# A change to a kernel

A Trainium2 kernel in Tile. Each change is traced through the code before it is run; then its result is given, and at the end why.

## The inputs

From the reference program:

~~~python
D_MODEL = 1024
BATCH = 1
SEQ = 256
DEPTH = 2
N_MEM = 256
MLSTM_HEADS = 4
MLSTM_HEAD_DIM = D_MODEL // 16
MLSTM_WIDTH = MLSTM_HEADS * MLSTM_HEAD_DIM
MLSTM_CHUNK = 64
MLSTM_CONV = 4
CONF_CHANNELS = D_MODEL // 4
CONF_KERNEL = 31
FOX_HEADS = 8
FOX_HEAD_DIM = D_MODEL // 16
FOX_WIDTH = FOX_HEADS * FOX_HEAD_DIM
FOX_BLOCK = 128
MIX_WIDTH = MLSTM_WIDTH + CONF_CHANNELS + FOX_WIDTH
XATTN_HEADS = 4
XATTN_HEAD_DIM = D_MODEL // 8
XATTN_WIDTH = XATTN_HEADS * XATTN_HEAD_DIM
D_FF = ((8 * D_MODEL // 3) + 255) // 256 * 256
N_EXPERTS = 8
TOP_K = 2
EXPERT_FF = D_FF
N_DENSE_LAYERS = (DEPTH + 1) // 2
N_MOE_LAYERS = DEPTH // 2
EPS = 1e-6
IN_SPLITS = (2 * MLSTM_WIDTH, MLSTM_WIDTH, MLSTM_WIDTH, MLSTM_HEADS, MLSTM_HEADS,
             2 * CONF_CHANNELS, FOX_WIDTH, FOX_WIDTH, FOX_WIDTH, FOX_HEADS)
IN_WIDTH = sum(IN_SPLITS)
IN_SPLIT_IDX = tuple(int(i) for i in np.cumsum(IN_SPLITS)[:-1])
kernel_name = "hybrid_mlstm_conformer_fox_moe_block"
~~~

The reference program's inputs, by name, type and shape:

~~~text
x: float32 [1, 256, 1024]
mem: float32 [1, 256, 1024]
norm_mix_w: float32 [2, 1024]
w_in: float32 [2, 1024, 3088]
mlstm_conv_w: float32 [2, 4, 512]
mlstm_conv_b: float32 [2, 512]
mlstm_b_i: float32 [2, 4]
mlstm_b_f: float32 [2, 4]
mlstm_norm_w: float32 [2, 256]
conf_conv_w: float32 [2, 31, 256]
conf_conv_b: float32 [2, 256]
conf_ln_w: float32 [2, 256]
conf_ln_b: float32 [2, 256]
fox_b_f: float32 [2, 8]
w_out: float32 [2, 1024, 1024]
norm_xattn_w: float32 [2, 1024]
norm_mem_w: float32 [2, 1024]
xattn_w_q: float32 [2, 1024, 512]
xattn_w_kv: float32 [2, 1024, 1024]
xattn_w_o: float32 [2, 512, 1024]
norm_ffn_w: float32 [2, 1024]
ffn_w_gate: float32 [1, 1024, 2816]
ffn_w_up: float32 [1, 1024, 2816]
ffn_w_down: float32 [1, 2816, 1024]
router_w: float32 [1, 1024, 8]
moe_w_gate: float32 [1, 8, 1024, 2816]
moe_w_up: float32 [1, 8, 1024, 2816]
moe_w_down: float32 [1, 8, 2816, 1024]
norm_final_w: float32 [1024]
~~~

## The kernel

This version passes the check below. Parts that the changes do not touch are left out, as marked.

~~~python
from contextlib import ExitStack, nullcontext
from itertools import chain, cycle, islice, repeat
import concourse.bass as bass
import concourse.tile as tile
from concourse import mybir
F32 = mybir.dt.float32
F32R = mybir.dt.float32r
BF16 = mybir.dt.bfloat16
I32 = mybir.dt.int32
AF = mybir.ActivationFunctionType
ALU = mybir.AluOpType
AX = mybir.AxisListType
PSUM = bass.MemoryType.PSUM
P = 128
T = 256
NT = T // P
D = 1024
KD = D // P
DEPTH = 2
FF = 2816
NFC = FF // 256
E = 8
EPS = 1e-6
NEG = -1e30
MAGIC = 1597463007.0
NSP = 132
NORMS = {"mix": 90, "xattn": 98, "mem": 106, "ffn": 114}
WOUT = (2, 3, 1, 0)
SEQ = ("ffmffcmf", "mcmmmcm")
TAPS = (4, 2)
# ... lines 31 to 37 stand in the diff
NSHORT = 4
PLACES = (None, 0, 4, 1, 5, 2, 6, 3)
GROUPS = ((0,), (1, 2), (3, 4), (5, 6), (7,))
KEEP = 20
def run(gen):
    for _ in gen:
        pass
def order(pattern, **gens):
    for c in pattern:
        yield from islice(gens[c], 1)
class Norm:
    pass
class Halves:
    def __init__(self, *tiles):
        self.tiles = tiles
    def __getitem__(self, at):
        p, s = at
        h = s.start // 1024
        return self.tiles[h][p, s.start - h * 1024:s.stop - h * 1024]
class Trunk:
# ... lines 58 to 65 stand in the diff
        self.build()
    def weight_order(self):
        a, o = self.a, []
        rows = lambda w, j: w[j * 256:(j + 1) * 256, :].rearrange("(k p) n -> p k n", p=P)
        xk = lambda l, j: (("xk", l, j), a["xk"][l, j])
        for l in range(DEPTH):
# ... lines 72 to 80 left out
            o += [(("out", l, j), rows(a["w_out"][l], j)) for j in WOUT]
# ... lines 82 to 85 left out
            o += [(("xo", l, j), rows(a["xattn_w_o"][l], j)) for j in range(2)]
            if l == 0:
                o += [xk(l + 1, 0)]
            if l % 2 == 0:
                m = l // 2
                gu = [(("gu", l, fc, k), a["ffn_gu"][m, fc, k]) for fc in range(NFC) for k in range(2)]
                dn = [(("dn", l, fc), rows(a["ffn_w_down"][m], fc)) for fc in range(NFC)]
            else:
                m = l // 2
# ... lines 95 to 101 stand in the diff
                o += dn[:1] + gu[:2]
                dn, gu = dn[1:], gu[2:]
            if l % 2 == 0:
                o += [xk(l + 1, 1)]
        return o
    def expert_gu(self, m, q, fc, hf):
        gu = self.a["moe_gu"]
        if q == 0:
            return gu[m, E - 1, fc, hf]
        return lambda: gu[m, bass.ds(self.ids[PLACES[q]], 1), fc, hf].rearrange("o p n -> p (o n)")
    def expert_dn(self, m, q, fc):
        dn = self.a["moe_w_down"]
        if q == 0:
            return dn[m, E - 1, fc * 256:(fc + 1) * 256, :].rearrange("(k p) n -> p k n", p=P)
        return lambda: dn[m, bass.ds(self.ids[PLACES[q]], 1), fc * 256:(fc + 1) * 256, :].rearrange(
            "o (k p) n -> p (o k) n", p=P)
    def load(self, src):
        src = src() if callable(src) else src
        slot = self.free.pop(0)
        st = slot()
# ... lines 122 to 131 stand in the diff
            for c in range(0, 1024, self.cut):
                s = slice(q * 1024 + c, q * 1024 + c + self.cut)
                with tc.issue_after(self.hold.ins) if self.hold else nullcontext():
                    nc.vector.tensor_tensor(wl[:, s], st[:, s], wh[:, s].bitcast(F32), op=ALU.subtract)
        self.free.append(slot)
        return wh, wl
    def spare(self):
        tile = self.big("wsp", F32, (P, 2048))
        self.free.append(lambda: tile)
        return self.free[-1]
    def stage(self):
        while self.free and self.nload < len(self.order):
            if self.free[0] is self.kept and self.nload >= len(self.order) - KEEP:
                self.free.pop(0)
                continue
            self.loaded.append(self.load(self.order[self.nload][1]))
            self.nload += 1
    def ahead(self, splits):
        while self.nsplit < min(splits, len(self.order)):
            self.stage()
            self.ready[self.order[self.nsplit][0]] = self.halve(*self.loaded.pop(0))
            self.nsplit += 1
        self.stage()
    def w(self, *key):
        assert self.order[self.nused][0] == key, (self.order[self.nused][0], key)
# ... lines 157 to 162 stand in the diff
        const = self.const = pool("const", 1)
        self.wst = pool("wst", STAGES[0])
# ... lines 165 to 171 stand in the diff
        self.nr = pool("nr", 2)
        self.prm = const.tile([P, DEPTH, NSP], F32, name="prm")
        nc.sync.dma_start(self.prm, a["prm"].rearrange("l p n -> p l n"))
        x = self.x = const.tile([P, NT, D], F32, name="x")
        for i in range(NT):
            nc.sync.dma_start(x[:, i, :], a["x"][0, i * P:(i + 1) * P, :])
        self.onesb = const.tile([P, P], BF16, name="onesb")
        nc.gpsimd.memset(self.onesb, 1.0)
        self.warm(WARM[0])
        with tc.tile_pool(name="mid", bufs=1) as self.md, tc.tile_pool(name="wkb", bufs=2) as self.wb:
            with tc.tile_pool(name="tmp", bufs=1) as tmp:
# ... lines 183 to 186 left out
                self.ident = const.tile([P, P], F32, name="ident")
                nc.vector.tensor_scalar(self.ident, jf, 0.0, None, op0=ALU.is_equal)
                self.identb = self.md.tile([P, P], BF16, name="identb")
                nc.vector.tensor_copy(self.identb, self.ident)
# ... lines 191 to 196 left out
                self.ones = const.tile([P, P], F32, name="ones")
                nc.vector.memset(self.ones, 1.0)
# ... lines 199 to 207 left out
                nc.vector.scalar_tensor_tensor(s2, sf, 0.0, s1, op0=ALU.is_equal, op1=ALU.add)
# ... lines 209 to 212 left out
                self.slots = const.tile([P, P], BF16, name="slots")
                nc.vector.tensor_copy(self.slots, sl)
# ... lines 215 to 218 left out
                self.before = const.tile([P, E, E], F32, name="before")
# ... lines 220 to 222 left out
            with tc.manual_schedule(engines={mybir.EngineType.Activation, mybir.EngineType.DVE}):
# ... lines 224 to 226 left out
                for i, b in blocks:
                    self.turn(self.norm, x[:, i, :], i, b)
                self.warm(WARM[1])
                self.ahead(1)
                for q in blocks[2:]:
                    square(*q)
                self.diagonals(self.norm)
                self.ahead(2)
            for l in range(DEPTH):
                self.mixer(l)
                self.xattn(l)
# ... lines 238 to 246 stand in the diff
            self.moe(0, 1)
    def warm(self, n):
        if n:
            ps = self.psum(name="wm")
            for _ in range(n):
                self.nc.tensor.matmul(ps[:, 0:P], self.onesb, self.onesb, start=True, stop=True)
    def paced(self):
        return self.tc.issue_after(self.mark.ins) if self.mark is not None else nullcontext()
    def urgent(self):
        return self.tc.high_priority(URGENT)
    def weave(self, main, fill, gap):
        main, fill = iter(main), iter(fill)
        while True:
            with self.urgent():
                if next(main, None) is None:
                    return
            t = 0.0
            while t < gap:
                c = next(fill, None)
                if c is None:
                    break
                t += c
    def psum(self, shape=(P, 512), name="ps"):
        return self.ps.tile(list(shape), F32, name=name, tag="ps")
    def big(self, name, dt=F32R, shape=(P, KD, T)):
        return self.t8.tile(list(shape), dt, name=name, tag="t8")
    def m4(self, name, shape):
        return self.md.tile(list(shape), F32, name=name, tag="m4", bufs=5)
    def m2(self, name, shape, dt=F32):
        return self.md.tile(list(shape), dt, name=name, tag="m2", bufs=6)
    def b2(self, name, shape, dt=F32):
        return self.wb.tile(list(shape), dt, name=name, tag="b2", bufs=6)
    def b1(self, name, shape, dt=F32):
        return self.wb.tile(list(shape), dt, name=name, tag="b1", bufs=6)
    def pick(self, h):
        return self.sel[:, h:h + 1].to_broadcast([P, P])
    def mm3(self, out, lh, ll, rh, rl, start, stop):
        nc = self.nc
        nc.tensor.matmul(out, ll, rh, start=start, stop=False)
        nc.tensor.matmul(out, lh, rl, start=False, stop=False)
        nc.tensor.matmul(out, lh, rh, start=False, stop=stop)
    def split(self, hi, lo, src, scale=None):
        self.split_hi(hi, src, scale)
        self.split_lo(hi, lo, src, scale)
    def split_hi(self, hi, src, scale=1.0):
        return self.nc.scalar.activation(hi, src, AF.Copy, scale=1.0 if scale is None else scale)
    def split_lo(self, hi, lo, src, scale=None):
        if scale is None:
            self.nc.vector.tensor_tensor(lo, src, hi.bitcast(F32), op=ALU.subtract)
        else:
            self.nc.vector.scalar_tensor_tensor(lo, src, scale, hi.bitcast(F32), op0=ALU.mult, op1=ALU.subtract)
# ... lines 298 to 305 left out
        for _ in range(3):
# ... lines 307 to 312 left out
        self.nc.scalar.activation(junk, src, AF.Square, scale=1.0 / 32, accum_out=ss)
# ... lines 314 to 323 left out
    def turn(self, n, src, i, b):
        nc = self.nc
        ps = self.psum((P, 4, P), "hnt")
        for k in range(4):
            nc.tensor.transpose(ps[:, k, :], src[:, b * 512 + k * P:b * 512 + (k + 1) * P], self.ident)
        parts = [(slice(None), b * 4 + k, slice(i * P, (i + 1) * P)) for k in range(4)]
        for k, o in enumerate(parts):
            self.turned = self.split_hi(n.h[0][o], ps[:, k, :], n.w[:, o[1]:o[1] + 1])
        for k, o in enumerate(parts):
            self.split_lo(n.h[0][o], n.h[1][o], ps[:, k, :], n.w[:, o[1]:o[1] + 1])
# ... lines 334 to 339 left out
    def diagonals(self, n):
        n.dg = [self.nr.tile([P, P], F32, name="ndg") for _ in range(NT)]
        for i, dg in enumerate(n.dg):
            self.nc.vector.tensor_scalar(dg, self.ident, self.columns(n)[:, i:i + 1], None, op0=ALU.mult)
        return n.dg
    def rows(self, n):
        if n.row is None:
            ps = self.psum(name="nrow")
            n.row = n.keep.tile([P, T], F32, name="nrow")
            for i, dg in enumerate(n.dg or self.diagonals(n)):
                self.nc.tensor.matmul(ps[:, i * P:(i + 1) * P], self.ones, dg, start=True, stop=True)
            self.nc.scalar.activation(n.row, ps[:, 0:T], AF.Copy)
        return n.row
    def both(self, n):
# ... lines 354 to 382 left out
    def scaled(self, n, dst, j, sc=None):
        def post(ps):
            o = dst[:, 2 * j:2 * j + 2, :]
            if sc is None:
                self.mark = self.nc.vector.tensor_tensor(o, ps, self.both(n), op=ALU.mult)
            else:
                self.mark = self.nc.vector.scalar_tensor_tensor(o, ps, sc, self.both(n), op0=ALU.mult, op1=ALU.mult)
# ... lines 390 to 394 left out
    def fm(self, key, hT, post):
        wh, wl = self.w(*key)
        ps = self.psum((P, 2, T), "fm")
        for b in range(2):
            for k in range(KD):
                fs = slice((b * KD + k) * P, (b * KD + k + 1) * P)
# ... lines 401 to 405 left out
    def tm(self, keys, hT, post):
        ps = [self.psum(name="tm") for _ in range(NT)]
        for hf in range(2):
            wh, wl = self.w(*keys[hf])
            for i in range(NT):
                ts = slice(i * P, (i + 1) * P)
                for k in range(4):
                    c = hf * 4 + k
                    fs = slice(k * 512, (k + 1) * 512)
# ... lines 415 to 420 left out
        ps = [[self.psum(name="pr") for _ in range(2)] for _ in range(NT)]
        nk = len(keys)
        def part(i, j, w):
            ts = slice(i * P, (i + 1) * P)
            for n in range(2):
                for k in range(2):
                    c = chunks[j] + k
                    fs = slice(k * 1024 + n * 512, k * 1024 + (n + 1) * 512)
                    self.mm3(ps[i][n], cT[0][:, c, ts], cT[1][:, c, ts], w[0][:, fs], w[1][:, fs],
                             j == 0 and k == 0, j == nk - 1 and k == 1)
                    yield 0.65
                if j == nk - 1:
                    self.flush(norm)
                    self.residual(i, n, ps[i][n], norm)
# ... lines 435 to 443 left out
        xs = self.x[:, i, n * 512:(n + 1) * 512]
# ... lines 445 to 464 left out
        nc.scalar.activation(lf, lf, AF.Exp, scale=-1.0)
# ... lines 466 to 479 left out
        for dst, src, n, f in ((self.ahl, ar, 12, 1.0), (self.nhl, mr, 4, -1.0)):
# ... lines 481 to 490 left out
        ps = self.psum(name="gc")
# ... lines 492 to 498 left out
        st = {}
# ... lines 500 to 520 left out
        def turn(h):
            pe, n = st[h]
            pt = self.psum(name="pt")
            for b in range(n // P):
                nc.tensor.transpose(pt[:, b * P:(b + 1) * P], pe[:, b * P:(b + 1) * P], self.ident)
            pT = self.b2("pT", (P, n))
            nc.scalar.activation(pT, pt[:, 0:n], AF.Copy)
            st[h] = pT
# ... lines 529 to 541 left out
        po, made = {}, {}
# ... lines 543 to 604 left out
        dg = [self.b1("dg", (P, P)) for _ in range(NT)]
# ... lines 606 to 684 left out
        prm = self.prm[:, l, :]
# ... lines 686 to 692 left out
        norm = self.norm
# ... lines 694 to 701 left out
            def post(ps):
                ag = self.b2("ag", (P, 2, T))
                nc.vector.tensor_tensor(ag, ps, self.both(norm), op=ALU.mult)
                sg = self.b1("sg", (P, T))
                nc.scalar.activation(sg, ag[:, 1, :], AF.Tanh, scale=0.5)
                nc.vector.scalar_tensor_tensor(u[:, j, 30:], sg, 1.0, ag[:, 0, :], op0=ALU.add, op1=ALU.mult)
            return post
        def conv(j):
            def post(ps):
                for b in range(2):
                    c = 2 * j + b
                    pad = self.b1("pad", (P, 3 + T))
                    nc.gpsimd.memset(pad[:, 0:3], 0.0)
                    nc.vector.tensor_tensor(pad[:, 3:], ps[:, b, :], self.rows(norm), op=ALU.mult)
                    cv = self.b1("cv", (P, T))
                    nc.vector.tensor_scalar(cv, pad[:, 3:], mw[:, c, 3:4], mb[:, c:c + 1], op0=ALU.mult, op1=ALU.add)
                    for t in range(3):
                        nc.vector.scalar_tensor_tensor(cv, pad[:, t:t + T], mw[:, c, t:t + 1], cv,
                                                       op0=ALU.mult, op1=ALU.add)
                    th = self.b1("th", (P, T))
                    nc.scalar.activation(th, cv, AF.Tanh, scale=0.5)
                    nc.vector.scalar_tensor_tensor(qk[:, c, :], th, 1.0, cv, op0=ALU.add, op1=ALU.mult)
# ... lines 724 to 749 left out
        nc.vector.tensor_scalar(hcol, self.columns(norm), 0.5, None, op0=ALU.mult)
# ... lines 751 to 764 left out
        self.norm = self.begin("xattn", l)
# ... lines 766 to 768 left out
        mid = self.xk(l, 0) if l == 0 else iter(())
        run(taps)
        norm = self.conf_norm(cat, hc, lw, lb)
        self.weave(order(SEQ[0], f=attn, m=heads, c=norm), mid, 0.8)
        run(mid)
        self.weave(order(SEQ[1], c=norm, m=heads), islice(wout, 16), 0.8)
        run(wout)
    def xattn(self, l):
# ... lines 777 to 780 left out
        norm = self.norm
# ... lines 782 to 799 left out
        steps = self.attend(4, scores, values, 4)
# ... lines 801 to 808 left out
        self.norm = self.begin("ffn", l)
# ... lines 810 to 814 left out
    def dense(self, j, l):
        nc = self.nc
        self.router = self.router_weights(0)
        norm = self.norm
# ... lines 819 to 822 left out
        self.norm = after = self.begin("mix", l + 1)
        ps = [[self.psum(name="fd") for _ in range(2)] for _ in range(NT)]
        def down(fc, hh, hl):
            wh, wl = self.w("dn", l, fc)
            for i in range(NT):
                ts = slice(i * P, (i + 1) * P)
                for n in range(2):
                    for k in range(2):
                        fs = slice(k * 1024 + n * 512, k * 1024 + (n + 1) * 512)
                        self.mm3(ps[i][n], hh[:, k, ts], hl[:, k, ts], wh[:, fs], wl[:, fs],
                                 fc == 0 and k == 0, fc == NFC - 1 and k == 1)
                    if fc == NFC - 1:
                        self.flush(after)
                        self.residual(i, n, ps[i][n], after)
        todo = []
        for fc in range(NFC):
            hid = [self.b2(f"hid{s}", (P, 2, T), F32R) for s in "hl"]
            for k in range(2):
                def post(gu):
                    g = self.m2("g", (P, 2, T))
                    nc.vector.tensor_tensor(g, gu, self.both(norm), op=ALU.mult)
                    s = self.b1("fs", (P, T))
                    nc.scalar.activation(s, g[:, 0, :], AF.Silu)
                    nc.vector.tensor_tensor(s, s, g[:, 1, :], op=ALU.mult)
                    self.split(hid[0][:, k, :], hid[1][:, k, :], s)
# ... lines 848 to 858 left out
    def route(self, hT, fill):
# ... lines 860 to 870 left out
        g1, g2 = [self.wb.tile([P, 256], F32, name="es")[:, 0:NT * E * E].rearrange("p (i e f) -> p i e f", i=NT, e=E)
                  for _ in range(2)]
# ... lines 873 to 890 left out
        pos = md.tile([P, NT, E], F32, name="pos")
# ... lines 892 to 894 left out
    def sort(self, pos, gates, pp):
# ... lines 896 to 899 left out
        space = lambda n: self.wb.tile([P, 256], F32, name="es")[:, 0:n * F * F]
# ... lines 901 to 936 left out
        self.ids = [nc.values_load(ids[0:1, r:r + 1], engines=[mybir.EngineType.SP], min_val=0, max_val=F - 1)
                    for r in range(F)]
        return *out, cap, mxi
    def moe(self, j, l):
        tc, nc, a, md, wb, sm = self.tc, self.nc, self.a, self.md, self.wb, self.sm
        hm = [md.tile([P, NT, D], F32R, name=f"hm{s}") for s in "hl"]
        norm = self.norm
        twice = md.tile([P, 2, C], BF16, name="twice")
        eye = md.tile([P, C], F32, name="eye")
        xs = md.tile([P, 2 * KD * C], F32R, name="xs")
        def halves(i, n):
            s = slice(n * 512, (n + 1) * 512)
            self.split(hm[0][:, i, s], hm[1][:, i, s], self.x[:, i, s])
        with tc.manual_schedule(engines={mybir.EngineType.DVE}), self.urgent():
            self.flush(norm)
            halves(0, 0)
            halves(0, 1)
            halves(1, 0)
            lg, pos, sel, pp = self.route(norm.h, lambda: halves(1, 1))
        self.split_ahead = 2
        self.cut = CUT[1]
        rms = norm.keep.tile([P, NT], F32, name="ncol")
        def gather(lists, xg):
            oh = lists[0][0]
            lo = C if lists[0][1] else 0
            w = len(lists) * P - lo
            ohs = oh.rearrange("p i n s -> p i (n s)")
# ... lines 964 to 992 stand in the diff
                if q:
                    q.pop(0)()
        def drain():
            while turns or downs or adds:
                behind()
        def later(step):
            downs.append(step)
            if len(downs) == 1:
                downs.insert(0, lambda: None)
        def evacuate(ps, oh, gate):
            y = []
            po = self.psum(name="eo")
            for i in range(NT):
                nc.tensor.transpose(po[:, i * P:(i + 1) * P], oh[:, i, :].bitcast(F32), self.ident)
            oT = wb.tile([P, T], F32R, name="oT", bufs=1)
            nc.vector.tensor_copy(oT, po[:, 0:T])
            for n in range(2):
                yh = wb.tile([P, 512], F32R, name="yh")
                yl = wb.tile([P, 512], F32R, name="yl")
                self.split(yh, yl, ps[n])
                y.append((yh, yl))
            adds.append(lambda: None)
            for i in range(NT):
                adds.append(lambda i=i: scatter(i, oT, y, gate))
        def scatter(i, oT, y, gate):
            ts = slice(i * P, (i + 1) * P)
            for n in range(2):
                pz = self.psum(name="ez")
                nc.tensor.matmul(pz, oT[:, ts], y[n][1], start=True, stop=False)
# ... lines 1022 to 1028 stand in the diff
                for k in range(2):
                    nc.tensor.transpose(pt[:, k, :], s[:, k * P:(k + 1) * P], self.ident)
                hh = wb.tile([P, 2, P], F32R, name="ehh", bufs=3)
                hl = wb.tile([P, 2, P], F32R, name="ehl", bufs=3)
                self.split(hh, hl, pt)
                later(lambda: down(fc, hh, hl))
            def down(fc, hh, hl):
                wh, wl = dn(fc)
                for n in range(2):
                    for k in range(2):
                        fs = slice(k * 1024 + n * 512, k * 1024 + (n + 1) * 512)
                        self.mm3(ps[n], hh[:, k, :], hl[:, k, :], wh[:, fs], wl[:, fs],
                                 fc == 0 and k == 0, fc == NFC - 1 and k == 1)
                if fc == NFC - 1:
                    evacuate(ps, oh, gate)
            for fc in range(NFC):
                pg = self.psum(name="eg")
                for hf in range(2):
                    wh, wl = gu(fc, hf)
                    for k in range(4):
# ... lines 1049 to 1122 stand in the diff
        nc.vector.tensor_tensor(nm, nm, rms, op=ALU.mult)
        for i in range(NT):
            nc.scalar.activation(gates[:, i, :], lg[:, i, :], AF.Exp, bias=nm[:, i:i + 1], scale=rms[:, i:i + 1])
        nc.vector.tensor_tensor(gates, gates, sel, op=ALU.mult)
        su = md.tile([P, NT], F32, name="esum")
        nc.vector.tensor_reduce(su, gates, axis=AX.X, op=ALU.add)
        nc.vector.reciprocal(su, su)
        nc.vector.tensor_tensor(gates, gates, su[:, :, None].to_broadcast([P, NT, E]), op=ALU.mult)
# ... lines 1131 to 1157 stand in the diff
        fetch = lambda src: self.halve(*self.load(src))
        gus, dns = a["moe_gu"], a["moe_w_down"]
        with tc.If(longest > P):
            with tc.For_i(0, E, 1) as ev:
                pick = sm.tile([P, E], F32, name="pick", bufs=1)
                nc.vector.tensor_scalar(pick, self.slots[:, 0:E], cnt[:, 0:1], None, op0=ALU.is_equal)
                nc.vector.tensor_scalar(cnt, cnt, 1.0, None, op0=ALU.add)
                col = sm.tile([P, 2, NT], F32, name="col", bufs=1)
                tmp = sm.tile([P, NT, E], F32, name="ptmp", bufs=1)
                for s, src in enumerate((pos, gates)):
                    nc.vector.tensor_tensor(tmp, src, pick[:, None, :].to_broadcast([P, NT, E]), op=ALU.mult)
                    nc.vector.tensor_reduce(col[:, s, :], tmp, axis=AX.X, op=ALU.add)
                off = sm.tile([P, 1], F32, name="off", bufs=1)
                nc.vector.tensor_tensor(pick, pick, cap, op=ALU.mult)
                nc.vector.tensor_reduce(off, pick, axis=AX.X, op=ALU.add)
                nc.vector.tensor_scalar(col[:, 0, :], col[:, 0, :], off, None, op0=ALU.subtract)
# ... lines 1174 to 1181 stand in the diff
                       xg, xr, oh[:, :, 0, :], lambda i: col[:, 1, i:i + 1])
                drain()
            self.final()
    def final_weights(self):
# ... lines 1186 to 1199 stand in the diff
            ss = self.nr.tile([P, 2], F32, name="fss")
            for b in range(2):
                self.square(self.x[:, i, b * 512:(b + 1) * 512], ss[:, b:b + 1])
            v = self.nr.tile([P, 1], F32, name="fsv")
            nc.vector.tensor_scalar(v, ss[:, 0:1], ss[:, 1:2], EPS, op0=ALU.add, op1=ALU.add)
            r = self.rsqrt(v, 1)
            for b in range(2):
                s = slice(b * 512, (b + 1) * 512)
                nc.vector.scalar_tensor_tensor(self.o[:, i, s], self.x[:, i, s], r, self.wf[:, s],
                                               op0=ALU.mult, op1=ALU.mult)
                nc.sync.dma_start(self.out[0, i * P:(i + 1) * P, s], self.o[:, i, s])
def trunk(tc, a, out):
    with ExitStack() as ctx:
        Trunk(ctx, tc, a, out)
def pack(inputs):
    import numpy as np
    g = {k: np.asarray(v) for k, v in inputs.items()}
    w = g["w_in"]
    cols = np.split(w, [512, 768, 1024, 1028, 1032, 1544, 2056, 2568, 3080], axis=2)
    m_qk, m_v, m_o, m_i, m_f, c_glu, f_q, f_k, f_v, f_f = cols
    def fm(m):
        L, _, n = m.shape
        return np.ascontiguousarray(m.reshape(L, KD, P, n // 256, 2, P).transpose(0, 3, 2, 4, 1, 5)).reshape(
            L, n // 256, P, 2 * KD * P)
    def tm(m):
        L = m.shape[0]
# ... lines 1226 to 1229 left out
    def chan(m):
        L = m.shape[0]
# ... lines 1232 to 1238 left out
    gates = np.zeros((DEPTH, KD, P, 64), w.dtype)
# ... lines 1240 to 1251 left out
    gu = fm(pair(g["ffn_w_gate"], g["ffn_w_up"], P))
# ... lines 1253 to 1271 left out
~~~

## The check

Each version is built for the chip and then run in the instruction-level simulator with its race detector on. The run must end, and the outputs must be finite and agree with the reference within bounds. A version can fail by a data race, a semaphore race, a deadlock, NaN or inf, wrong values, a read of memory that it has not written, or a refusal by the build. The simulator fills memory that was never written with NaN and refuses most reads of bytes that still belong to an earlier tile. Tile gives a tile its slot at its first write; tiles of one tag take their slots in the order in which the code first writes them, while other ready work may be reordered; a deadlock over slots is found when the kernel is built. The race detector takes semaphore waits and drains, with what follows from them, as order. Queue order serves between TensorE's matmuls and transposes, except in the row-tile case below; on another engine it does not order a compute instruction's write after an earlier compute instruction's read, whatever the distance. It also counts as data races, when nothing orders them, two engines on one PSUM bank and 32-partition quadrant, reads included; two matmuls from different row tiles of one tiling mode into one bank and quadrant; and two Pool instructions in which different Q7 cores both read or both write the same 16 partitions, the cores being counted from each operand's start partition. A wait on an engine's compute instruction covers its earlier compute instructions. Most reads of SBUF or PSUM bytes last written under another tensor's name are refused, padding included.

## Change 1, to the kernel above

~~~diff
--- before.py
+++ after.py
@@ -31,7 +31,7 @@
 LEAD = 1
 CUT = (512, 1024)
 STAGES = (4, 1)
-HALVES = (5, 2)
+HALVES = (5, {"wh": 2, "wl": 1})
 WARM = (40, 72)
 URGENT = 500
 C = 64
@@ -58,8 +58,8 @@
     def __init__(self, ctx, tc, a, out):
         self.ctx, self.tc, self.nc, self.a, self.out = ctx, tc, tc.nc, a, out
         self.order = self.weight_order()
-        self.loaded, self.ready = [], {}
-        self.nload = self.nsplit = self.nused = 0
+        self.loaded, self.ready, self.parts, self.due = [], {}, {}, {}
+        self.nload = self.nsplit = self.nused = self.now = 0
         self.mark = self.hold = self.kept = None
         self.split_ahead = 1
         self.cut = CUT[0]
@@ -95,7 +95,7 @@
                 gu = [(("gu", l, q * NFC + fc, k), self.expert_gu(m, q, fc, k))
                       for q in range(E) for fc in range(NFC) for k in range(2)]
                 dn = [(("dn", l, q * NFC + fc), self.expert_dn(m, q, fc)) for q in range(E) for fc in range(NFC)]
-            lead = 3 if l % 2 == 0 else 6
+            lead = 3 if l % 2 == 0 else 4
             o += gu[:lead]
             gu = gu[lead:]
             while gu or dn:
@@ -122,10 +122,11 @@
         dst = st.rearrange("p (a b) -> p a b", b=src.shape[2]) if len(src.shape) == 3 else st
         self.fetched = self.nc.sync.dma_start(dst, src)
         return slot, st
+    def halves(self, name):
+        return Halves(*[next(self.pools[name]).tile([P, 1024], F32R, name=name) for _ in range(2)])
     def halve(self, slot, st):
         nc, tc = self.nc, self.tc
-        pools = [next(self.pools) for _ in range(2)]
-        wh, wl = [Halves(*[p.tile([P, 1024], F32R, name=n) for p in pools]) for n in ("wh", "wl")]
+        wh, wl = self.halves("wh"), self.halves("wl")
         for q in range(2):
             s = slice(q * 1024, (q + 1) * 1024)
             self.halved = nc.scalar.activation(wh[:, s], st[:, s], AF.Copy)
@@ -157,6 +158,56 @@
         self.nused += 1
         self.ahead(self.nused + self.split_ahead)
         return self.ready.pop(key)
+    def post(self, n, where, step):
+        self.due.setdefault((self.now + n, where), []).append(step)
+    def places(self, *where):
+        for w in where:
+            for step in self.due.pop((self.now, w), ()):
+                step()
+    def high(self, i, q):
+        if i >= len(self.order) or i < self.nsplit:
+            return
+        if q == 0:
+            self.stage()
+            self.parts[i] = *self.loaded.pop(0), self.halves("wh"), self.halves("wl")
+        _, st, wh, _ = self.parts[i]
+        s = slice(q * 1024, (q + 1) * 1024)
+        self.nc.scalar.activation(wh[:, s], st[:, s], AF.Copy)
+    def low(self, i, q):
+        if i not in self.parts:
+            return
+        slot, st, wh, wl = self.parts[i]
+        s = slice(q * 1024, (q + 1) * 1024)
+        with self.tc.issue_after(self.hold.ins) if self.hold else nullcontext():
+            self.nc.vector.tensor_tensor(wl[:, s], st[:, s], wh[:, s].bitcast(F32), op=ALU.subtract)
+        if q == 1:
+            self.hold = None
+            self.ready[self.order[i][0]] = wh, wl
+            del self.parts[i]
+            self.free.append(slot)
+            self.stage()
+    def slot(self, key, *products):
+        t = self.nused
+        assert self.order[t][0] == key, (self.order[t][0], key)
+        self.now += 1
+        if t + 1 < len(self.order) and t + 1 >= self.nsplit and t + 1 not in self.parts:
+            self.high(t + 1, 0)
+            self.high(t + 1, 1)
+        self.places("act")
+        self.high(t + 2, 0)
+        self.low(t + 1, 0)
+        self.places("dve mid", "act mid")
+        self.high(t + 2, 1)
+        self.low(t + 1, 1)
+        w = self.ready.pop(key)
+        products[0](*w)
+        self.places("pe mid")
+        products[1](*w)
+        self.places("pe")
+        self.nused += 1
+    def rest(self):
+        self.now += 1
+        self.places("act", "dve mid", "act mid", "pe mid", "pe")
     def build(self):
         tc, nc, ctx, a = self.tc, self.nc, self.ctx, self.a
         pool = lambda name, bufs, **k: ctx.enter_context(tc.tile_pool(name=name, bufs=bufs, **k))
@@ -165,7 +216,7 @@
         slot = lambda p: lambda: p.tile([P, 2048], F32, name="wst")
         self.free = [slot(self.wst)] * STAGES[0]
         self.wp = pool("wp", HALVES[0])
-        self.pools = repeat(self.wp)
+        self.pools = {n: repeat(self.wp) for n in ("wh", "wl")}
         self.ps = pool("ps", 8, space=PSUM)
         self.sm = pool("sm", 4)
         self.t8 = pool("t8", 6)
@@ -238,9 +289,11 @@
                 if l % 2 == 0:
                     self.dense(l // 2, l)
         with tc.tile_pool(name="emid", bufs=1) as self.md, tc.tile_pool(name="ewkb", bufs=2) as self.wb, \
-                tc.tile_pool(name="wst2", bufs=STAGES[1]) as wst2, tc.tile_pool(name="wp2", bufs=HALVES[1]) as wp2:
+                tc.tile_pool(name="wst2", bufs=STAGES[1]) as wst2, ExitStack() as more:
             self.free += [slot(wst2)] * STAGES[1]
-            self.pools = cycle([self.wp] * HALVES[0] + [wp2] * HALVES[1])
+            for n, k in HALVES[1].items():
+                p = more.enter_context(tc.tile_pool(name=f"{n}2", bufs=k))
+                self.pools[n] = cycle([self.wp] * HALVES[0] + [p] * k)
             self.xg = [self.big("xg", shape=(P, 2 * KD * P)) for _ in range(2)]
             self.spare()
             self.kept = self.spare()
@@ -964,29 +1017,44 @@
             xg = [t.rearrange("p (k s t) -> p k s t", s=2, t=C) if short else t.rearrange("p (s k t) -> p k s t", s=2, t=P)
                   for t, (_, short) in zip(xg, lists)]
             xr = wb.tile([P, len(lists)], F32, name=f"xr{len(lists)}")
+            at = [slice(m * P + (C if short else 0), (m + 1) * P) for m, (_, short) in enumerate(lists)]
+            ps = {}
+            def products(k):
+                ps[k] = self.psum(name="xg")
+                for s in range(2):
+                    for i in range(NT):
+                        nc.tensor.matmul(ps[k][:, lo:lo + w], hm[1 - s][:, i, k * P:(k + 1) * P], ohs[:, i, lo:lo + w],
+                                         start=s == 0 and i == 0, stop=s == 1 and i == NT - 1)
+            def highs(k):
+                for t, c in zip(xg, at):
+                    self.split_hi(t[:, k, 0], ps[k][:, c], norm.w[:, k:k + 1])
+            def lows(k):
+                for t, c in zip(xg, at):
+                    self.split_lo(t[:, k, 0], t[:, k, 1], ps[k][:, c], norm.w[:, k:k + 1])
+            def scales():
+                ps["r"] = self.psum(name="xr")
+                for m in range(len(lists)):
+                    for i in range(NT):
+                        nc.tensor.matmul(ps["r"][:, m:m + 1], oh[:, i, m, :].bitcast(F32), rms[:, i:i + 1],
+                                         start=i == 0, stop=i == NT - 1)
+            def keep_scales():
+                nc.vector.tensor_copy(xr, ps["r"][:, 0:len(lists)])
             def steps():
                 for k in range(KD):
-                    ks = slice(k * P, (k + 1) * P)
-                    ps = self.psum(name="xg")
-                    for s in range(2):
-                        for i in range(NT):
-                            nc.tensor.matmul(ps[:, lo:lo + w], hm[1 - s][:, i, ks], ohs[:, i, lo:lo + w],
-                                             start=s == 0 and i == 0, stop=s == 1 and i == NT - 1)
-                    at = [slice(m * P + (C if short else 0), (m + 1) * P) for m, (_, short) in enumerate(lists)]
-                    for t, c in zip(xg, at):
-                        self.split_hi(t[:, k, 0], ps[:, c], norm.w[:, k:k + 1])
-                    for t, c in zip(xg, at):
-                        self.split_lo(t[:, k, 0], t[:, k, 1], ps[:, c], norm.w[:, k:k + 1])
-                    if k % 2:
-                        yield 1.0
-                ps = self.psum(name="xr")
-                for m in range(len(lists)):
-                    for i in range(NT):
-                        nc.tensor.matmul(ps[:, m:m + 1], oh[:, i, m, :].bitcast(F32), rms[:, i:i + 1],
-                                         start=i == 0, stop=i == NT - 1)
-                nc.vector.tensor_copy(xr, ps[:, 0:len(lists)])
-                yield 1.0
-            return xg, xr, steps()
+                    products(k)
+                    highs(k)
+                    lows(k)
+                    yield
+                scales()
+                keep_scales()
+            def spread(n):
+                for k in range(KD):
+                    self.post(n + k, "pe", lambda k=k: products(k))
+                    self.post(n + k + 1, "act mid", lambda k=k: highs(k))
+                    self.post(n + k + 2, "dve mid", lambda k=k: lows(k))
+                self.post(n + KD, "pe", scales)
+                self.post(n + KD + 1, "dve mid", keep_scales)
+            return xg, xr, steps, spread
         turns, downs, adds = [], [], []
         def behind():
             for q in (turns, downs, adds):
@@ -1022,7 +1090,7 @@
                 nc.tensor.matmul(pz, oT[:, ts], y[n][0], start=False, stop=True)
                 xs = self.x[:, i, n * 512:(n + 1) * 512]
                 nc.vector.scalar_tensor_tensor(xs, pz, gate(i), xs, op0=ALU.mult, op1=ALU.add)
-        def expert(gu, dn, x, xr, oh, gate, at=lambda fc: None, pre=()):
+        def expert(gu, dn, x, xr, oh, gate):
             ps = [self.psum(name="ed") for _ in range(2)]
             def turn(fc, s):
                 pt = self.psum((P, 2, P), "et")
@@ -1049,74 +1117,135 @@
                         c = hf * 4 + k
                         fs = slice(k * 512, (k + 1) * 512)
                         self.mm3(pg, x[:, c, 0], x[:, c, 1], wh[:, fs], wl[:, fs], c == 0, c == KD - 1)
-                if fc == 0:
-                    run(pre)
                 s = wb.tile([P, 256], F32, name="es")
                 nc.scalar.activation(s, pg[:, 0:256], AF.Silu, scale=xr)
                 nc.vector.scalar_tensor_tensor(s, pg[:, 256:512], xr, s, op0=ALU.mult, op1=ALU.mult)
                 behind()
                 turns.append(lambda fc=fc, s=s: turn(fc, s))
-                at(fc)
-        def short(gu, dn, x, xr, oh, gate, at):
-            ps = [self.psum(name="ed") for _ in range(2)]
+        pending = []
+        def long(x, xr):
+            def part(pg, hf, k, wh, wl):
+                c = hf * 4 + k
+                fs = slice(k * 512, (k + 1) * 512)
+                self.mm3(pg, x[:, c, 0], x[:, c, 1], wh[:, fs], wl[:, fs], c == 0, c == KD - 1)
+            def chain(pg):
+                s = wb.tile([P, 256], F32, name="es")
+                h = [wb.tile([P, 2, P], F32R, name=f"eh{p}", bufs=3) for p in "hl"]
+                pt = self.psum((P, 2, P), "et")
+                def turn():
+                    for k in range(2):
+                        nc.tensor.transpose(pt[:, k, :], s[:, k * P:(k + 1) * P], self.ident)
+                self.post(1, "act", lambda: nc.scalar.activation(s, pg[:, 0:256], AF.Silu, scale=xr))
+                self.post(1, "dve mid", lambda: nc.vector.scalar_tensor_tensor(
+                    s, pg[:, 256:512], xr, s, op0=ALU.mult, op1=ALU.mult))
+                self.post(1, "pe", turn)
+                self.post(2, "act", lambda: self.split_hi(h[0], pt))
+                self.post(2, "dve mid", lambda: self.split_lo(*h, pt))
+                return h
+            def down(ps, h, n, k, start, stop, wh, wl):
+                fs = slice(k * 1024 + n * 512, k * 1024 + (n + 1) * 512)
+                self.mm3(ps[n], h[0][:, k, :], h[1][:, k, :], wh[:, fs], wl[:, fs], start, stop)
+            return part, chain, down
+        def short(x, xr):
             both = x.rearrange("p k s t -> p k (s t)")
             comb = wb.tile([P, C], F32, name="comb")
             nc.vector.tensor_scalar(comb, eye, xr, None, op0=ALU.mult)
-            def turn(fc, g):
+            def part(pg, hf, k, wh, wl):
+                c = hf * 4 + k
+                fs = slice(k * 512, (k + 1) * 512)
+                for w in (wl, wh):
+                    nc.tensor.matmul(pg, both[:, c], w[:, fs], start=c == 0 and w is wl, stop=c == KD - 1 and w is wh)
+            def chain(pg):
+                g = wb.tile([P, 512], F32, name="eg", bufs=1)
+                s = wb.tile([P, 256], F32, name="es")[:, 0:2 * C].rearrange("p (k t) -> p k t", t=C)
+                h = wb.tile([P, 2, P], F32R, name="ehh", bufs=3)
+                hs = h.rearrange("p k (s t) -> p k s t", t=C)
                 pt = self.psum((P, 4, C), "et")
-                for b in range(4):
-                    nc.tensor.matmul(pt[:, b, :], g[:, b * P:(b + 1) * P], comb, start=True, stop=True)
-                s = wb.tile([P, 256], F32, name="es")[:, 0:2 * C].rearrange("p (k t) -> p k t", t=C)
-                nc.scalar.activation(s, pt[:, 0:2, :], AF.Silu)
-                nc.vector.tensor_tensor(s, s, pt[:, 2:4, :], op=ALU.mult)
-                h = wb.tile([P, 2, P], F32R, name="ehh", bufs=3).rearrange("p k (s t) -> p k s t", t=C)
-                self.split(h[:, :, 0, :], h[:, :, 1, :], s)
-                later(lambda: down(fc, h))
-            def down(fc, h):
-                wh, wl = dn(fc)
-                for n in range(2):
-                    for k in range(2):
-                        fs = slice(k * 1024 + n * 512, k * 1024 + (n + 1) * 512)
-                        for w in (wl, wh):
-                            nc.tensor.matmul(ps[n], h[:, k].rearrange("p s t -> p (s t)"), w[:, fs], start=fc == 0 and k == 0 and w is wl,
-                                             stop=fc == NFC - 1 and k == 1 and w is wh)
-                if fc == NFC - 1:
-                    evacuate(ps, oh, gate)
+                def turn():
+                    for b in range(4):
+                        nc.tensor.matmul(pt[:, b, :], g[:, b * P:(b + 1) * P], comb, start=True, stop=True)
+                self.post(1, "act", lambda: nc.scalar.activation(g, pg, AF.Copy))
+                self.post(1, "pe mid", turn)
+                self.post(2, "act", lambda: nc.scalar.activation(s, pt[:, 0:2, :], AF.Silu))
+                self.post(2, "dve mid", lambda: nc.vector.tensor_tensor(s, s, pt[:, 2:4, :], op=ALU.mult))
+                self.post(2, "act mid", lambda: self.split_hi(hs[:, :, 0, :], s))
+                self.post(3, "dve mid", lambda: self.split_lo(hs[:, :, 0, :], hs[:, :, 1, :], s))
+                return h
+            def down(ps, h, n, k, start, stop, wh, wl):
+                fs = slice(k * 1024 + n * 512, k * 1024 + (n + 1) * 512)
+                for w in (wl, wh):
+                    nc.tensor.matmul(ps[n], h[:, k], w[:, fs], start=start and w is wl, stop=stop and w is wh)
+            return part, chain, down
+        def leave(ps, oh, gate):
+            y = [[wb.tile([P, 512], F32R, name=f"y{p}") for p in "hl"] for _ in range(2)]
+            po = self.psum(name="eo")
+            oT = wb.tile([P, T], F32R, name="oT", bufs=1)
+            def rows():
+                for i in range(NT):
+                    nc.tensor.transpose(po[:, i * P:(i + 1) * P], oh[:, i, :].bitcast(F32), self.ident)
+            def scatter(pz, i, n):
+                for v in y[n][::-1]:
+                    nc.tensor.matmul(pz, oT[:, i * P:(i + 1) * P], v, start=v is y[n][1], stop=v is y[n][0])
+            def add(pz, i, n):
+                xs = self.x[:, i, n * 512:(n + 1) * 512]
+                nc.vector.scalar_tensor_tensor(xs, pz, gate(i), xs, op0=ALU.mult, op1=ALU.add)
+            rows()
+            for n in range(2):
+                self.post(1 + n, "act", lambda n=n: self.split_hi(y[n][0], ps[n]))
+                self.post(1 + n, "dve mid", lambda n=n: self.split_lo(*y[n], ps[n]))
+            self.post(1, "dve mid", lambda: nc.vector.tensor_copy(oT, po[:, 0:T]))
+            for n in range(2):
+                for i in range(NT):
+                    pz = self.psum(name="ez")
+                    self.post(2 + 2 * n + i, "pe", lambda pz=pz, i=i, n=n: scatter(pz, i, n))
+                    self.post(3 + 2 * n + i, "dve mid", lambda pz=pz, i=i, n=n: add(pz, i, n))
+        def expert_slots(q, kind, x, xr, oh, gate, at):
+            ps = [self.psum(name="ed") for _ in range(2)]
+            part, chain, down = kind(x, xr)
             for fc in range(NFC):
                 pg = self.psum(name="eg")
                 for hf in range(2):
-                    wh, wl = gu(fc, hf)
-                    for k in range(4):
-                        c = hf * 4 + k
-                        fs = slice(k * 512, (k + 1) * 512)
-                        for w in (wl, wh):
-                            nc.tensor.matmul(pg, both[:, c], w[:, fs], start=c == 0 and w is wl,
-                                             stop=c == KD - 1 and w is wh)
-                g = wb.tile([P, 512], F32, name="eg", bufs=1)
-                nc.scalar.activation(g, pg, AF.Copy)
-                behind()
-                turns.append(lambda fc=fc, g=g: turn(fc, g))
+                    self.slot(("gu", l, q * NFC + fc, hf), *[
+                        lambda wh, wl, k=k: [part(pg, hf, j, wh, wl) for j in (k, k + 1)] for k in (0, 2)])
+                h = chain(pg)
+                def downs(fc=fc, h=h):
+                    steps = [lambda wh, wl, n=n: [
+                        down(ps, h, n, k, fc == 0 and k == 0, fc == NFC - 1 and k == 1, wh, wl) for k in range(2)]
+                        for n in range(2)]
+                    self.slot(("dn", l, q * NFC + fc), *steps)
+                    if fc == NFC - 1:
+                        leave(ps, oh, gate)
                 at(fc)
+                if pending:
+                    pending.pop(0)()
+                pending.append(downs)
         groups = {}
-        lists = (pos, None)
-        def prepare(n):
+        def lists_of(n):
             places = GROUPS[n]
             oh = wb.tile([P, NT, len(places), P], F32R, name="oh")
             which = [(oh, q % 2 == 1) for q in places]
-            for i in range(NT):
-                for m, q in enumerate(places):
-                    p = pos[:, i, E - 1:E] if q == 0 else by[0][:, i, PLACES[q]:PLACES[q] + 1]
-                    src = twice.rearrange("p s t -> p (s t)") if which[m][1] else self.slots
-                    at = nc.vector.tensor_scalar(oh[:, i, m, :], src, p, None, op0=ALU.is_equal)
-            if n == 0:
-                self.hold = at
-            xg, xr, steps = gather(which, [self.xg[q // 2 % 2] if q % 2 == 0 else xs for q in places])
+            def mark(i, m, q):
+                p = pos[:, i, E - 1:E] if q == 0 else by[0][:, i, PLACES[q]:PLACES[q] + 1]
+                src = twice.rearrange("p s t -> p (s t)") if which[m][1] else self.slots
+                return nc.vector.tensor_scalar(oh[:, i, m, :], src, p, None, op0=ALU.is_equal)
+            marks = [lambda i=i, m=m, q=q: mark(i, m, q) for i in range(NT) for m, q in enumerate(places)]
+            xg, xr, steps, spread = gather(which, [self.xg[q // 2 % 2] if q % 2 == 0 else xs for q in places])
             groups[n] = oh, xg, xr
-            return steps
+            return marks, steps, spread
+        def prepare():
+            marks, steps, _ = lists_of(0)
+            for m in marks:
+                self.hold = m()
+            return steps()
+        def spread(n):
+            marks, _, rest = lists_of(n)
+            for i, m in enumerate(marks):
+                self.post(1 + i, "dve mid", m)
+            rest(1 + len(marks))
         with self.urgent():
-            first = prepare(0)
+            first = prepare()
             self.columns(norm, rms)
-            run(islice(first, KD // 2))
+            run(first)
         nm = md.tile([P, NT], F32, name="emax")
         nc.vector.tensor_reduce(nm, lg, axis=AX.X, op=ALU.max, negate=True)
         gates = md.tile([P, NT, E], F32, name="gates")
@@ -1131,27 +1260,24 @@
         *by, cap, mxi = self.sort(pos, gates, pp)
         nc.vector.tensor_copy(twice, self.slots[:, None, 0:C].to_broadcast([P, 2, C]))
         nc.vector.tensor_tensor(eye, self.ident[:, 0:C], self.ident[:, C:P], op=ALU.add)
-        for n, places in enumerate(GROUPS):
-            oh, xg, xr = groups.pop(n)
-            for m, q in enumerate(places):
-                steps = iter(())
-                def at(fc):
-                    nonlocal steps
-                    self.hold = None
-                    if q == E - 1 and fc == NFC - 3:
-                        self.final_weights()
-                    if m == len(places) - 1 and fc == 3 and n + 1 < len(GROUPS):
-                        steps = prepare(n + 1)
-                    next(steps, None)
-                gu = lambda fc, hf, q=q: self.w("gu", l, q * NFC + fc, hf)
-                dn = lambda fc, q=q: self.w("dn", l, q * NFC + fc)
-                gate = lambda i, q=q: gates[:, i, E - 1:E] if q == 0 else by[1][:, i, PLACES[q]:PLACES[q] + 1]
-                if q % 2:
-                    short(gu, dn, xg[m], xr[:, m:m + 1], oh[:, :, m, :], gate, at)
-                else:
-                    expert(gu, dn, xg[m], xr[:, m:m + 1], oh[:, :, m, :], gate, at, first if q == 0 else ())
         longest = nc.values_load(mxi[0:1, 0:1], min_val=0, max_val=T + P - C)
-        drain()
+        with tc.manual_schedule(engines={mybir.EngineType.PE, mybir.EngineType.Activation, mybir.EngineType.DVE}):
+            for n, places in enumerate(GROUPS):
+                oh, xg, xr = groups.pop(n)
+                for m, q in enumerate(places):
+                    def at(fc):
+                        if q == E - 1 and fc == NFC - 6:
+                            self.final_weights()
+                        if m == len(places) - 1 and fc == 2 and n + 1 < len(GROUPS):
+                            spread(n + 1)
+                    gate = lambda i, q=q: gates[:, i, E - 1:E] if q == 0 else by[1][:, i, PLACES[q]:PLACES[q] + 1]
+                    expert_slots(q, short if q % 2 else long, xg[m], xr[:, m:m + 1], oh[:, :, m, :], gate, at)
+            for _ in range(2):
+                self.rest()
+            for step in pending:
+                step()
+            while self.due:
+                self.rest()
         self.final()
         cnt = md.tile([P, 1], F32, name="no")
         nc.vector.memset(cnt, 1.0)
@@ -1174,8 +1300,8 @@
                 oh = wb.tile([P, NT, 1, P], F32R, name="oh1", tag="oh")
                 for i in range(NT):
                     nc.vector.tensor_scalar(oh[:, i, 0, :], self.slots, col[:, 0, i:i + 1], None, op0=ALU.is_equal)
-                (xg,), xr, steps = gather([(oh, False)], [self.xg[1]])
-                run(steps)
+                (xg,), xr, steps, _ = gather([(oh, False)], [self.xg[1]])
+                run(steps())
                 expert(lambda fc, hf: fetch(gus[j, bass.ds(ev, 1), fc, hf].rearrange("o p n -> p (o n)")),
                        lambda fc: fetch(dns[j, bass.ds(ev, 1), fc * 256:(fc + 1) * 256, :].rearrange(
                            "o (k p) n -> p (o k) n", p=P)),
@@ -1186,14 +1312,18 @@
         nc = self.nc
         assert self.kept not in self.free
         self.wf = self.kept()[:, 0:D]
+        ps = [self.psum((P, 4, P), "wf") for b in range(2)]
+        dg = {}
+        def diagonal(k):
+            dg[k] = self.nr.tile([P, P], F32, name="ndg")
+            nc.vector.tensor_scalar(dg[k], self.ident, self.prm[:, 0, 124 + k:125 + k], None, op0=ALU.mult)
+        for k in range(8):
+            b = k // 4
+            self.post(1 + k, "dve mid", lambda k=k: diagonal(k))
+            self.post(1 + k, "pe", lambda k=k: nc.tensor.matmul(ps[k // 4][:, k % 4, :], self.ones, dg[k], start=True, stop=True))
         for b in range(2):
-            ps = self.psum((P, 4, P), "wf")
-            for k in range(4):
-                c = 124 + b * 4 + k
-                dg = self.nr.tile([P, P], F32, name="ndg")
-                nc.vector.tensor_scalar(dg, self.ident, self.prm[:, 0, c:c + 1], None, op0=ALU.mult)
-                nc.tensor.matmul(ps[:, k, :], self.ones, dg, start=True, stop=True)
-            nc.scalar.activation(self.wf[:, b * 512:(b + 1) * 512], ps.rearrange("p k t -> p (k t)"), AF.Copy)
+            self.post(5 + 4 * b, "act", lambda b=b: nc.scalar.activation(
+                self.wf[:, b * 512:(b + 1) * 512], ps[b].rearrange("p k t -> p (k t)"), AF.Copy))
     def final(self):
         nc = self.nc
         for i in range(NT):
~~~

### Trace

1. The hunks in order.
 - `HALVES[1]` becomes two pool sizes, wh 2 and wl 1.
 - `__init__` adds `parts`, `due`, `now`. `lead` goes from 6 to 4.
 - `halve` takes its tiles through `halves(name)`.
 - New `post`, `places`, `high`, `low`, `slot`, `rest`.
 - `pools` becomes a dict, and pools "wh2" and "wl2" replace "wp2".
 - `gather` is cut into products, highs, lows, scales and a `spread`.
 - `long`, `short`, `leave` and `expert_slots` replace the old expert path in the main loop. Tags es, ehh, ehl, eg, yh, yl, oT, comb, oh and PSUM tag "ps" are touched.
 - The loop runs under `manual_schedule` for PE, Activation and DVE, with `longest` loaded before it. The `If` body calls `steps()`, and `final_weights` posts its work.

2. Does the weight order match the keys? The order is `gu[:4]`, then repeated `dn[:1] + gu[:2]`: gu0 (two), gu1 (two), dn0, gu2, dn1. In `expert_slots`, fc 0 finds `pending` empty. At fc 1 dn0 runs after both gu, at fc 2 dn1. `pending` carries over experts, so q=1 fc 0 is followed by dn of q=0 fc 10. The last fc (87 counted over all experts) is followed by dn 86, then `for step in pending` gives dn 87. There are 176 gu and 88 dn, 264 in all, and every assert in `slot` holds.

3. Does `high` take the right loaded weight? Let N0 be the first MoE entry. With `split_ahead = 2` set in the last `xattn`, `nsplit` is N0+2. Slot N0 finds N0+1 below `nsplit`, already in `ready`, so `high(t + 1, 0)` is not called; `high(t + 2, 0)` pops `loaded[0]`, which is N0+2. Later slots find t+1 in `parts`. `stage()` runs before each pop, so a free buffer is filled first. At the end `i >= len(self.order)` and `i not in self.parts` return. Each `low` of q=1 gives the slot back, so `free` is non-empty for `fetch` in the `If`.

4. Can the half tiles lock up? Steady state, wh: 7 tiles. `high(t+2, 1)` writes half number 2t+5 and reuses 2t-2, which is weight t-1, used up in the previous slot. wl: 6 tiles; `low(t+1, 1)` writes 2t+3 and reuses 2t-3, weight t-2.
 The transition: only wp's 5 serve at first. In slot N0 the wh tiles are N0 (2), N0+1 (2) and N0+2 half 0, which makes five. `high(N0+2, 1)` must then wait for N0 half 0, read by `products[0]` later in the text of that slot. Those products are on PE and need only N0's halves, made earlier, and xg, written by `run(first)`. No PE instruction before them needs an ACT instruction behind that `high`. ACT waits briefly and continues.

5. Are the `h` tiles complete before dn reads them? Let a chain be made at slot N (gu half 1). dn of the previous fc is N+1, gu N+2 and N+3, own dn N+4. Long writes its last part at N+2 "dve mid". Short's `split_lo` is at N+3 "dve mid". The very first dn is at N+3, where the expert is long (q=0). For the final short expert: dn 86 is N+1, two `rest()` are N+2 and N+3, dn 87 is N+4. This closes.
 Within the chain: Silu (act N+1), multiply (dve mid N+1), transpose (pe N+1), hi (act N+2), lo (dve mid N+2). Short: copy to g (act N+1), `turn` at pe mid N+1, Silu at act N+2, multiply, then hi in "act mid" of the same slot. Each read follows its write in the text.

6. PSUM, 8 slots of one tag, all first written by PE in fixed order. Lives:
 - ed, 2.
 - eg, from gu half 0 to N+1, so 1.
 - et, N+1 to N+2, so 1.
 - gather: `products(k)` at n+k "pe", `highs` at n+k+1, `lows` at n+k+2 "dve mid", before product k+2 at the end of that slot. So 2, the xr tile included.
 - ez, written at "pe" and read at the next "dve mid", so 1.
 With leave at L: old ed are read at L+1 and L+2, and the new ed is first written at L+3. ez runs L+2 to L+6. The next spread is called at L+5 (fc 2), and its first product is no earlier than L+8. The peak is therefore about 2+1+1+2 = 6. `wf` adds one after all gathers are over. No PE write waits on something behind itself.

7. SBUF tags. es: period three slots, at most about one live, two buffers. "eg" (one buffer): read at pe mid N+1, next written at N+4. yh/yl: two each, written L+1 and L+2, read to L+5, next use 33 slots later. oT: one buffer, same. oh: group n+2 is marked in the last member of group n+1 at fc 2, while the last `rows()` of group n ran at the first fc of group n+1; two buffers suffice. ehh/ehl: three, at most two live.

8. Is the next group's input ready and not overwriting a live one? Marks for two members take slots 1 to 4, products 5 to 12, `lows` end at 14, `keep_scales` at 14. From fc 2 to the next expert there are dn plus 8×3 = 25 slots. So `comb`, built in `short` from `xr`, follows `keep_scales`. xs and `self.xg[q // 2 % 2]`: q=0 uses xg[0] while group 1 fills xs and xg[1]; q=2 uses xg[1] while group 2 fills xs and xg[0]; and so on. No live input is overwritten.

9. `final_weights` at q=7, fc 5: 166 gu and 81 dn used, 247. Its assert needs `kept` out of `free`. Loads into kept stop at entry 244 (264-20). With 9 buffers its last entry lies in 235 to 243, freed by slot 242 with `nload` at 244 to 252, so `stage` drops it. The diagonals are written dve mid 1+k and read pe 1+k; the copies at act 5 and 9 follow products 1–4 and 5–8. Seventeen slots remain, and `while self.due` takes any residue.

10. Operands. `scalar_tensor_tensor(s, pg[:, 256:512], xr, s)` and the short multiply have one PSUM tensor each, as the Trainium skill on PSUM requires of VectorE. GpSimd gets no new work. The accumulation flags still have one group per tile: `start=v is y[n][1]` first, `stop=v is y[n][0]` last, and dn starts only at fc 0, k 0 for each n. Lambdas bind `k`, `n`, `i`, `q` by default arguments or run at once. The space of the half pools falls by 4 KiB.

11. Removed `drain()` before `final()`: only the old `expert` fills `turns`, `downs`, `adds`, and it now runs solely in the `If`, which drains. The residual adds end in `while self.due`. `hold` is set by the last mark of `prepare` and cleared in the first `low` with q=1. `longest` reads `mxi` after `sort`.

12. Weighing. No fault was found. The riskiest new access is the wh write `high(N0+2, 1)` waiting on a reader later in the text; it closes because `products[0](*w)` on PE depends on nothing behind it. What remains uncertain is how the builder joins the PE manual region to the free one before it. The forecast is a pass.

Verdict before the run: it passes the check (chance of passing: 83 in 100).

### Result

The version passed the check. It also gave the right result on a Trainium2 chip.

## Why change 1 passed

A near version read memory that it had not written, or went out of bounds:

~~~text
RuntimeError: Attempt to read data for sbuf tensor ehh_13770 (id: 2426) accessed memory that's potentially conflicting with
  - ehh_13574 (line 1160, 
~~~

From that version to this one:

~~~diff
--- before.py
+++ after.py
@@ -60,5 +60,5 @@
         self.order = self.weight_order()
         self.loaded, self.ready, self.parts, self.due = [], {}, {}, {}
-        self.nload = self.nsplit = self.nused = 0
+        self.nload = self.nsplit = self.nused = self.now = 0
         self.mark = self.hold = self.kept = None
         self.split_ahead = 1
@@ -160,8 +160,8 @@
         return self.ready.pop(key)
     def post(self, n, where, step):
-        self.due.setdefault((self.nused + n, where), []).append(step)
+        self.due.setdefault((self.now + n, where), []).append(step)
     def places(self, *where):
         for w in where:
-            for step in self.due.pop((self.nused, w), ()):
+            for step in self.due.pop((self.now, w), ()):
                 step()
     def high(self, i, q):
@@ -190,5 +190,6 @@
         t = self.nused
         assert self.order[t][0] == key, (self.order[t][0], key)
-        if t + 2 > self.nsplit and t + 1 not in self.parts and t + 1 < len(self.order) and self.order[t + 1][0] not in self.ready:
+        self.now += 1
+        if t + 1 < len(self.order) and t + 1 >= self.nsplit and t + 1 not in self.parts:
             self.high(t + 1, 0)
             self.high(t + 1, 1)
@@ -206,6 +207,6 @@
         self.nused += 1
     def rest(self):
+        self.now += 1
         self.places("act", "dve mid", "act mid", "pe mid", "pe")
-        self.nused += 1
     def build(self):
         tc, nc, ctx, a = self.tc, self.nc, self.ctx, self.a
@@ -1272,4 +1273,6 @@
                     gate = lambda i, q=q: gates[:, i, E - 1:E] if q == 0 else by[1][:, i, PLACES[q]:PLACES[q] + 1]
                     expert_slots(q, short if q % 2 else long, xg[m], xr[:, m:m + 1], oh[:, :, m, :], gate, at)
+            for _ in range(2):
+                self.rest()
             for step in pending:
                 step()
@@ -1317,8 +1320,8 @@
         for k in range(8):
             b = k // 4
-            self.post(k, "dve mid", lambda k=k: diagonal(k))
-            self.post(k, "pe", lambda k=k: nc.tensor.matmul(ps[k // 4][:, k % 4, :], self.ones, dg[k], start=True, stop=True))
+            self.post(1 + k, "dve mid", lambda k=k: diagonal(k))
+            self.post(1 + k, "pe", lambda k=k: nc.tensor.matmul(ps[k // 4][:, k % 4, :], self.ones, dg[k], start=True, stop=True))
         for b in range(2):
-            self.post(4 + 4 * b, "act", lambda b=b: nc.scalar.activation(
+            self.post(5 + 4 * b, "act", lambda b=b: nc.scalar.activation(
                 self.wf[:, b * 512:(b + 1) * 512], ps[b].rearrange("p k t -> p (k t)"), AF.Copy))
     def final(self):
~~~

The weakest place is the end of the loop. The last expert is short. Its final chain is made at slot N. dn 86 takes N+1, which leaves no gu slots before dn 87 reads `h`. The short chain posts hi at `self.post(2, "act mid"` and lo at `self.post(3, "dve mid"`, so `h` is complete in place N+3. `for _ in range(2):` / `self.rest()` spends N+2 and N+3, and dn 87 falls at N+4.

The near version has no such rests, and dn 87 ran at N+2. It also keyed posts by `self.nused`, which `slot` raises only at its end; every chain post therefore fell one slot later, with hi at N+3 and lo at N+4. dn 87 thus read a tile not yet written. Its ehh bytes still belonged to an earlier ehh tile, as the message says; the tag has three buffers. The pair is likely fc 10 and fc 7 of the last expert. The rule, that most reads must follow a write under that name, comes from the check and the message.

Earlier dns were safe there: two gu slots put a short expert's dn at N+4, and lo at "dve mid" precedes the products. A rest before dn 87 could not raise `self.nused` without breaking the lookup in the key assert, so `now` is separate. With `now` but no rests, lo would still come after dn 87 (not run).

The trace in hindsight. The forecast was right. Step 5 decided it: "dn 86 is N+1, two `rest()` are N+2 and N+3, dn 87 is N+4" is exactly the spot where the near version failed. A statement of step 10 is false: it says that the flags have one accumulation group per tile, but the short expert's et tile, the wf tiles and the xr tile of a two-member group hold several. This does no harm, because each group has its own columns and is complete before the next one in its tile starts. Recounts agree: 264 entries, 247 used at q=7 fc 5 with 17 left, wh reuse 2t-2, wl reuse 2t-3, lows ending at 14, and 4 KiB saved. Step 6 leaves the eo tile out of its list; it is read at L+1, before the gather starts, so the peak of 6 stands. Step 12 named the wh transition as riskiest, whereas the run pointed to the loop's end. The result settles the open doubt about joining the PE manual region to the earlier code. Steps 3 and 9 lean partly on the staging code.

To carry over. When work is posted a fixed number of slots ahead in a software pipeline, count the slots again at the drain, where the filler slots are missing, and check that the last consumer still follows its last posted write. Check also whether the slot counter is raised before or after the posts are keyed.
